# A change to a kernel

A Trainium2 kernel in raw Bass. Each change is traced through the code before it is run; then its result is given, and at the end why.

## The inputs

From the reference program:

~~~python
D_MODEL = 1024
BATCH = 1
SEQ = 1024
DEPTH = 1
CHUNK = 64
Q_BLOCK = 128
PLE_DIM = 256
D_FF = 4 * D_MODEL
EPS = 1e-6
GLA_HEADS = 4
GLA_DK = D_MODEL // 16
GLA_DV = D_MODEL // 8
GLA_GATE_RANK = 16
GLA_TAU = 16.0
GLA_WIDTH = GLA_HEADS * GLA_DV
MLA_HEADS = 8
MLA_NOPE = 64
MLA_ROPE = 32
MLA_V = 64
MLA_QK = MLA_NOPE + MLA_ROPE
MLA_Q_RANK = 256
MLA_KV_RANK = 128
MLA_WIDTH = MLA_HEADS * MLA_V
ROPE_THETA = 10000.0
D_MIX = GLA_WIDTH + MLA_WIDTH
IN_SPLITS = (GLA_HEADS * GLA_DK, GLA_HEADS * GLA_DK, GLA_WIDTH, GLA_GATE_RANK,
             GLA_WIDTH, MLA_Q_RANK, MLA_KV_RANK, MLA_ROPE)
D_IN = (GLA_HEADS * GLA_DK * 2 + GLA_WIDTH * 2 + GLA_GATE_RANK
        + MLA_Q_RANK + MLA_KV_RANK + MLA_ROPE)
CTX_LEN = 256
GRID_W = 64
N_MIXERS = 3
N_ATTN = (DEPTH + 2) // N_MIXERS
N_FNET = (DEPTH + 1) // N_MIXERS
N_RWKV = DEPTH // N_MIXERS
NORM_EPS = 1e-6
DA_HEADS = 8
DA_HEAD_DIM = D_MODEL // DA_HEADS // 2
ROPE_BASE = 10000.0
SUBLN_EPS = 1e-5
FN_GROUPS = 8
def setup_inputs(seed=0):
    out = dict(first_inputs(seed))
    for name, value in second_inputs(seed + 1).items():
        if name != "x":
            out[name + "_2"] = value
    return out
def setup_inputs(seed=0):
    import zlib
    import numpy as np
    out = dict(_drawn_inputs(seed))
    spreads = {}
    factors = {'gla_gate_b': 3.049,
     'mla_q_norm': 7.237,
     'mla_kv_norm': 3.843,
     'qk_norm_q': 6.832,
     'qk_norm_k': 6.745,
     'ple_norm': 4.795,
     'b_ple_gate': 4.874,
     'ctx_2': 8.0,
     'c_ctx_2': 7.507,
     'norm_gain_2': 8.0,
     'ada_b_2': 8.0,
     'final_gain_2': 7.722,
     'da_lam_q_2': 8.0,
     'da_lam_k_2': 8.0,
     'da_subln_gain_2': 22.15}
    for name, (base, spread) in spreads.items():
        noise = np.random.default_rng([zlib.crc32(name.encode()), seed]).standard_normal(out[name].shape)
        drawn = base * np.exp(spread * noise) if base else spread * noise
        out[name] = jnp.asarray(drawn.astype(out[name].dtype))
    for name, factor in factors.items():
        out[name] = (out[name] * factor).astype(out[name].dtype)
    return out
~~~

## The kernel

This version passes the check below. Parts that the changes do not touch are left out, as marked.

~~~python
from contextlib import ExitStack
import concourse.bass as bass
from concourse import mybir
F32 = mybir.dt.float32
F32R = mybir.dt.float32r
I32 = mybir.dt.int32
ALU = mybir.AluOpType
ACT = mybir.ActivationFunctionType
AX = mybir.AxisListType
P = 128
S = 1024
D = 1024
TT = S // P
KT = D // P
NCOL = 512
HALVES = S // NCOL
CTX = 256
CT = CTX // P
EPS = 1e-6
GH, GDK, GDV, GR = 4, 64, 128, 16
MH, MNOPE, MROPE, MV, MQK = 8, 64, 32, 64, 96
MQR, MKVR = 256, 128
DH, DD = 8, 64
D_FF = 4096
LAMBDA_INIT = 0.2
SLOTS = 4
RING = 4
class Tiles:
    def __init__(self):
        self.halves = [None, None]
    def __getitem__(self, at):
        rows, k, cols = at
        half, i = divmod(k, KT // 2)
        return self.halves[half][rows, i, cols]
class Chip:
    def __init__(self, nc, ctx):
        self.nc, self.ctx = nc, ctx
        self.used = []
        self.Xhi, self.Xlo = Tiles(), Tiles()
        self.out_stored = nc.alloc_semaphore("out_stored")
    def sb(self, name, shape, dt=F32, ctx=None):
        return (ctx or self.ctx).enter_context(self.nc.sbuf_tensor(name, shape, dt))
    def hold_x(self, name, ctx, halves=(0, 1)):
# ... lines 44 to 49 stand in the diff
        s = self.nc.alloc_semaphore(name)
        self.used.append(s)
        return s
    def renew_semaphores(self):
        nc, used = self.nc, self.used
        with nc.Block() as block:
            @block.gpsimd
            def _(pool):
                numbers = sorted(s.num for s in used)
                at = 0
                for i in range(1, len(numbers) + 1):
                    if i == len(numbers) or numbers[i] != numbers[i - 1] + 1:
                        nc.gpsimd.sem_clear(range(numbers[at], numbers[i - 1] + 1))
                        at = i
        for s in used:
            nc.release_semaphore(s)
        self.used = []
def constants(nc, chip, a):
# ... lines 68 to 75 left out
    with ExitStack() as ctx:
# ... lines 77 to 91 left out
class Weights:
    def __init__(self, chip, name, ctx, groups, done=None):
# ... lines 94 to 96 left out
        self.hi = c.sb(f"{name}_w_hi", [P, 2, KT, NCOL], F32R, ctx=ctx)
        self.lo = c.sb(f"{name}_w_lo", [P, 2, KT, NCOL], F32R, ctx=ctx)
# ... lines 99 to 104 left out
        self.first = [sum(len(x) for x in groups[:g]) for g in range(len(groups) + 1)]
# ... lines 106 to 108 left out
    def load_chunk(self, sp, n):
# ... lines 110 to 112 left out
        at = 0
        for piece in (ap if isinstance(ap, list) else [ap]):
            w = piece.shape[1]
            sp.dma_start(self.stage[:, n % SLOTS, at:at + w], piece).then_inc(self.loaded[n % SLOTS], 16)
            at += w
    def _loads(self, n):
        return sum(len(ap) if isinstance(ap, list) else 1 for m, (_, _, ap) in enumerate(self.chunks[:n + 1])
# ... lines 120 to 122 left out
        return sum(x.shape[1] for x in ap) if isinstance(ap, list) else ap.shape[1]
# ... lines 124 to 156 left out
def project_and_prepare(nc, chip, a, d):
# ... lines 158 to 178 left out
    RING = 4
# ... lines 180 to 182 left out
    with ExitStack() as ctx:
        sb = lambda n, s, dt=F32: c.sb("pp_" + n, s, dt, ctx=ctx)
        sem = lambda n: c.sem("pp_" + n, ctx)
        free = c.H[:].rearrange("p a n -> p (a n)")
        zc = free[:, 0:TT * ZW].rearrange("p (t n) -> p t n", t=TT)
        at = TT * ZW
# ... lines 189 to 195 left out
        with ExitStack() as early:
            rows = c.sb("pp_rows", [P, 4, D], ctx=early)
# ... lines 198 to 200 left out
        ring = sb("ring", [P, RING, NCOL])
# ... lines 202 to 222 left out
        v_hi, v_lo = sb("v_hi", [P, MH, MV], F32R), sb("v_lo", [P, MH, MV], F32R)
# ... lines 224 to 230 left out
        z_loaded = [sem(f"z_loaded{i}") for i in range(SLOTS)]
        w_loaded = [sem(f"w_loaded{i}") for i in range(2 * SLOTS)]
        w_hi_ready, w_lo_ready = sem("w_hi_ready"), sem("w_lo_ready")
        result_ready, copied, z_stored = sem("result_ready"), sem("copied"), sem("z_stored")
        stored = [sem(f"stored{i}") for i in range(RING)]
# ... lines 236 to 280 left out
        def _(sp):
            def load_z(k):
                r = slice(k * P, (k + 1) * P)
                if k >= SLOTS:
                    sp.wait_ge(w_lo_ready, k - SLOTS + 1)
                sp.dma_start(stage[:, k % SLOTS, 0:GR], w_in[r, g_low:g_r]).then_inc(z_loaded[k % SLOTS], 16)
                sp.dma_start(stage[:, k % SLOTS, GR:ZW], w_in[r, c_q:c_q + ZW - GR]).then_inc(z_loaded[k % SLOTS], 16)
            def load(g, k):
                sp.wait_ge(w_lo_ready, SLOTS + k // 2 + 1 if g == 1 else (g - 1) * KT + k + 1)
                sp.dma_start(piece_stage[:, k], w_in[k * P:(k + 1) * P, first_col[g]:first_col[g] + GW])\
                    .then_inc(w_loaded[k], 16)
            def load_x(t):
                if t >= 4:
                    sp.wait_ge(x_scaled, t - 3)
                sp.dma_start(rows[:, t % 4], a["x"][0, t * P:(t + 1) * P, :]).then_inc(x_loaded[t], 16)
# ... lines 296 to 310 left out
            for n, place in enumerate(u_rows):
                load_x(4 + n)
                sp.dma_start(w_f[:, n, 0:place.shape[1]], place).then_inc(u_loaded[n], 16)
# ... lines 314 to 316 left out
            def store_values(t):
                sp.wait_ge(v_lo_ready, t + 1)
                sp.dma_start(d["mv_hi"][:, t].rearrange("h p v -> p h v"), v_hi[:].bitcast(F32)).then_inc(v_out, 16)
                sp.dma_start(d["mv_lo"][:, t].rearrange("h p v -> p h v"), v_lo[:].bitcast(F32)).then_inc(v_out, 16)
# ... lines 321 to 349 left out
        def _(pool):
            def split_lo(g, k):
                raw, _, _ = staged(g, k)
                pool.wait_ge(w_hi_ready, g * KT + k + 1)
                nc.gpsimd.tensor_tensor(w_lo[:, k, columns(g)], raw, w_hi[:, k, columns(g)].bitcast(F32), ALU.subtract)\
                    .then_inc(w_lo_ready, 1)
# ... lines 356 to 406 left out
        def _(act):
            def split_hi(g, k):
                raw, arrived, count = staged(g, k)
                act.wait_ge(arrived, count)
                if g:
                    act.wait_ge(result_ready, first_out[max(g - 1, 1)])
                nc.scalar.activation(w_hi[:, k, columns(g)], raw, ACT.Copy).then_inc(w_hi_ready, 1)
            def split_up(n):
                act.wait_ge(u_loaded[n], 16)
                nc.scalar.activation(u_dst[n][0], w_f[:, n, 0:u_rows[n].shape[1]], ACT.Copy).then_inc(u_hi_ready, 1)
            def store(n):
                _, held, place = result(n)
                act.wait_ge(copied, n + 1)
                act.dma_start(place, held).then_inc(stored[n % RING], 16)
            def take(n):
                g, o = outs[n]
                act.wait_ge(result_ready, n + 1)
# ... lines 424 to 433 left out
                if n - first_out[1] >= RING:
                    act.wait_ge(stored[n % RING], 16 * stores_at(n - RING))
# ... lines 436 to 526 left out
            for i in range(RING):
                n = max(m for m in range(first_out[1], len(outs)) if m % RING == i)
                act.wait_ge(stored[i], 16 * stores_at(n))
# ... lines 530 to 688 left out
        def _(pe):
            def project(s):
# ... lines 691 to 698 left out
                for k in range(part * KT // parts, (part + 1) * KT // parts):
                    if o == 0:
                        pe.wait_ge(w_lo_ready, g * KT + k + 1)
# ... lines 702 to 713 left out
                if part == parts - 1:
                    last.then_inc(result_ready, 1)
# ... lines 716 to 777 left out
def gated_linear_attention(nc, chip, a, d):
    c = chip
    CH = 4
    UT = CH * P
    UNITS = [(h, p) for h in range(TT // CH) for p in range(GH // 2)]
# ... lines 783 to 785 left out
    CHUNKS = len(UNITS) * CH
    BLOCKS = ([(0, 0, P, 0, P)] + [(1, at, 64, 0, 64) for at in range(0, P, 64)] +
              [(NQ - 1, at, 32, 0, 32) for at in range(0, P, 32)] + [(2, at, 16, 16, 16) for at in range(0, P, 32)])
    with ExitStack() as ctx:
        sb = lambda n, s, dt=F32: c.sb("gla_" + n, s, dt, ctx=ctx)
        sem = lambda n: c.sem("gla_" + n, ctx)
# ... lines 792 to 813 left out
        on = sb("on", [P, 2, CH, 2 * GDV])
# ... lines 815 to 825 left out
        loaded, mask_loaded, v_loaded, gate_loaded = (
            sem(x) for x in ("loaded", "mask_loaded", "v_loaded", "gate_loaded"))
        qk_loaded = [sem(f"qk_loaded{i}") for i in range(2)]
# ... lines 829 to 849 left out
        def _(sp):
# ... lines 851 to 862 left out
            ):
                sp.dma_start(place, src).then_inc(s, 16)
# ... lines 865 to 886 left out
        def _(pool):
# ... lines 888 to 896 left out
            def prep(u, part):
                h, p = UNITS[u]
                kk = kT[:, p, h * UT:(h + 1) * UT]
                pool.wait_ge(qk_loaded[h], 32)
                if u >= 2 and part == 1:
                    pool.wait_ge(st_used, 2 * CH * (u - 1))
                for need, src, dst in ((), ((1, expo[:, 0], 0), (2, expo[:, 1], 1)), ((3, expo[:, 0], 2), (5, expn[:], 3)),
                                       ((7, expo[:, 1], 4),))[part]:
                    pool.wait_ge(exp_ready, 7 * u + need)
                    nc.gpsimd.tensor_tensor(ks[:, u % 2, dst], kk, src, ALU.mult).then_inc(k_used, 1)
# ... lines 907 to 919 left out
        def _(act):
            act.wait_ge(gl_turned, 1)
            nc.scalar.activation(glowT[:, 0:NCOL], banks[0][0:GR, :], ACT.Copy).then_inc(gl_ready, 1)
            nc.scalar.activation(glowT[:, NCOL:S], banks[1][0:GR, :], ACT.Copy).then_inc(gl_ready, 1)
# ... lines 924 to 965 left out
            def keys(n):
# ... lines 967 to 1007 left out
        def _(dve):
# ... lines 1009 to 1021 left out
            def prep(u, part):
# ... lines 1023 to 1025 left out
                dve.wait_ge(qk_loaded[h], 32)
                def decayed(i, need, src):
                    dve.wait_ge(exp_ready, 7 * u + need)
                    nc.vector.tensor_tensor(qs[:, par, i], qq, src, ALU.mult).then_inc(q_used, 1)
# ... lines 1030 to 1069 left out
            def advance(n):
# ... lines 1071 to 1074 left out
                for hd in range(2):
                    rows, cols = slice(64 * hd, 64 * hd + 64), slice(GDV * hd, GDV * (hd + 1))
# ... lines 1077 to 1138 left out
        def _(pe):
# ... lines 1140 to 1153 left out
            def scores(n):
# ... lines 1155 to 1165 left out
                for lv, at, n_s, ahead, n_t in BLOCKS:
                    at_s, at_t = i * P + at, i * P + at + ahead
                    for hd in range(2):
                        rows = slice(64 * hd, 64 * hd + 64)
# ... lines 1170 to 1229 left out
            pe.wait_ge(v_loaded, 16)
# ... lines 1231 to 1245 left out
def latent_attention(nc, chip, a, d):
    c = chip
    HEADS_OUT = GH * GDV // P
    QT = S // P
    PER = QT // 2
    U = MH * PER
    G = U // 2
    KB = QT + 1
    CHUNKS = 3
    BUF = 4
# ... lines 1256 to 1262 left out
        cut = (late + 1) // 2
# ... lines 1264 to 1269 left out
        for base, place, keys in ((W, 0, QT - r), (0, QT - r, r + 2)):
# ... lines 1271 to 1275 left out
    with ExitStack() as ctx:
        sb = lambda n, s, dt=F32: c.sb("ma_" + n, s, dt, ctx=ctx)
        sem = lambda n: c.sem("ma_" + n, ctx)
        q_hi, q_lo = sb("q_hi", [MQK, 2, S], F32R), sb("q_lo", [MQK + 1, 2, S], F32R)
        k_hi, k_lo = sb("k_hi", [MQK + 1, 2, S], F32R), sb("k_lo", [MQK, 2, S], F32R)
        v = sb("v", [P, 2, TT, 2, MV], F32R)
        prob = sb("prob", [P, BUF, KB * P])
        pT_hi, pT_lo = sb("pT_hi", [P, 2, KB + 1, W], F32R), sb("pT_lo", [P, 2, KB + 1, W], F32R)
        o_low, o_sum = sb("o_low", [MV, NCOL]), sb("o_sum", [P, NCOL])
        low_score, sums, inv = (sb(x, [P, U, 2]) for x in ("low_score", "sums", "inv"))
# ... lines 1286 to 1290 left out
        qk_loaded, v_loaded = [[sem(f"{x}{i}") for i in range(2)] for x in ("qk_loaded", "v_loaded")]
# ... lines 1292 to 1309 left out
        def _(sp):
            for h in range(MH):
                if h >= 2:
                    sp.wait_ge(scored, 2 * PER * (h - 1))
                for place, src in ((q_hi[:, h % 2], d["mqk_hi"][0, h]), (k_hi[0:MQK, h % 2], d["mqk_hi"][1, h]),
                                   (k_lo[:, h % 2], d["mqk_lo"][1, h]), (q_lo[0:MQK, h % 2], d["mqk_lo"][0, h])):
                    sp.dma_start(place.bitcast(F32), src).then_inc(qk_loaded[h % 2], 16)
                if h >= 2:
                    sp.wait_ge(o_ready, 2 * (h - 1))
                for place, src in ((v[:, h % 2, :, 0], d["mv_hi"][h].rearrange("t p v -> p t v")),
                                   (v[:, h % 2, :, 1], d["mv_lo"][h].rearrange("t p v -> p t v"))):
                    sp.dma_start(place.bitcast(F32), src).then_inc(v_loaded[h % 2], 16)
                if h == 1:
                    sp.dma_start(c.H[:], a["x"][0].rearrange("(t p) n -> p t n", p=P)).then_inc(x_loaded, 16)
            for i in range(2):
                for place, at in ((c.mod_bias[:, i], 0), (mod_scale[:, i], D)):
                    sp.dma_start(place, d["mod_row"][i, at:at + D].rearrange("(k p) -> p k", p=P)).then_inc(mod_loaded, 16)
# ... lines 1327 to 1354 left out
        def _(pe):
            pe.wait_ge(mask_copied, 4)
            def score(u, z):
                h = u // PER
                s = h % 2
                qt, blocks, _ = parts(u)[z]
                if u % PER == 0 and z == 0:
                    pe.wait_ge(qk_loaded[s], 64 * (h // 2 + 1))
# ... lines 1363 to 1367 left out
                keys = blocks * P
                tile = score_tile(u, z)
                for at in range(0, keys, NCOL):
                    end = min(at + NCOL, keys)
# ... lines 1372 to 1391 left out
            def values(n):
# ... lines 1393 to 1395 left out
                if half == 0:
                    pe.wait_ge(lo_ready, CHUNKS * n)
                    if g:
                        pe.wait_ge(o_sum_ready, g)
                    if 2 * g % PER == 0:
                        pe.wait_ge(v_loaded[s], 32 * (h // 2 + 1))
# ... lines 1402 to 1427 left out
        def _(act):
# ... lines 1429 to 1434 left out
            def exp(u, z):
                _, blocks, first = parts(u)[z]
                act.wait_ge(low_score_ready, 2 * u + z + 1)
                if u >= BUF:
                    act.wait_ge(turned, CHUNKS * (u - BUF + 1))
# ... lines 1440 to 1442 left out
            def high(u, i):
                m = CHUNKS * u + i
                _, blocks, place, b = chunk(u, i)
# ... lines 1446 to 1475 left out
        def _(dve):
# ... lines 1477 to 1481 left out
            def invert(u):
                dve.wait_ge(exp_ready, 2 * u + 2)
                nc.vector.reciprocal(inv[:, u], sums[:, u]).then_inc(inv_ready, 1)
            def low(u, i):
                m = CHUNKS * u + i
                _, blocks, place, b = chunk(u, i)
# ... lines 1488 to 1515 left out
def residual_to_differential(nc, chip, a, d):
# ... lines 1517 to 1529 left out
    DP_AT = PROJ2_AT + PK
# ... lines 1531 to 1534 left out
    DPG = len(GROUPS)
    CHUNKS = DP_AT + DPG * KT
# ... lines 1537 to 1545 left out
    N = len(outs)
    done_at = [sum(x[0] <= p for x in outs) for p in range(DPG)]
    first_of = [sum(x[0] < p for x in outs) for p in range(DPG)]
    ropes = [n for n in range(N) if outs[n][1] in ("q", "k")]
# ... lines 1550 to 1552 left out
    has_low = [x[1] != "z" for x in outs]
    lows_upto = [sum(has_low[:n + 1]) for n in range(N)]
# ... lines 1555 to 1560 left out
    with ExitStack() as ctx:
        sb = lambda n, s, dt=F32: c.sb("rm_" + n, s, dt, ctx=ctx)
        sem = lambda n: c.sem("rm_" + n, ctx)
# ... lines 1564 to 1570 left out
        with ExitStack() as early:
            h_hi, h_lo = (c.sb(f"rm_h_{x}", [P, FT, S], F32R, ctx=early) for x in ("hi", "lo"))
        with ExitStack() as middle:
            ple = lambda n, s, dt=F32: c.sb("rm_" + n, s, dt, ctx=middle)
            pT_hi, pT_lo = ple("pT_hi", [P, PK, S], F32R), ple("pT_lo", [P, PK, S], F32R)
            proj_hi, proj_lo = ple("proj_hi", [P, PK, NCOL], F32R), ple("proj_lo", [P, PK, NCOL], F32R)
            bias, logit = ple("bias", [P, D]), ple("logit", [P, 2, NCOL])
        ctx_hi, ctx_lo = (c.sb(f"ctx_{x}", [P, KT, CTX], F32R, ctx=ctx) for x in ("hi", "lo"))
# ... lines 1579 to 1593 left out
        w_hi_ready, w_lo_ready = sem("w_hi_ready"), sem("w_lo_ready")
# ... lines 1595 to 1603 left out
        gate_ready, proj_ready, logit_ready, sig_ready, mul_ready, ple_added, full_ready = (
            sem(x) for x in ("gate_ready", "proj_ready", "logit_ready", "sig_ready", "mul_ready", "ple_added", "full_ready"))
        ctx_loaded = [sem(f"ctx_loaded{j}") for j in range(CT)]
        dsem = lambda n: c.sem("dp_" + n, ctx)
        result_ready = dsem("result_ready")
        copied, roped, product_ready, sine_ready = dsem("copied"), dsem("roped"), dsem("product_ready"), dsem("sine_ready")
# ... lines 1610 to 1615 stand in the diff
                half, k = divmod(n, KT)
                return w_out[k * P:(k + 1) * P, half * NCOL:(half + 1) * NCOL]
            if n < GATE_AT:
                g, x = divmod(n - MLP_AT, 2 * KT)
                which, k = divmod(x, KT)
                if which == 0:
# ... lines 1622 to 1630 left out
            cols = slice(half * NCOL, (half + 1) * NCOL)
# ... lines 1632 to 1647 left out
        tok_of = lambda t: slice(t * P, (t + 1) * P)
        cols_of = lambda half: slice(half * NCOL, (half + 1) * NCOL)
# ... lines 1650 to 1655 left out
        def columns(n):
            _, kind, f, at = outs[n]
            return slice(S, S + CTX) if kind == "context" else cols_of(at)
        width = lambda n: CTX if outs[n][1] == "context" else NCOL
        def stored_before(engine, n):
            if n >= 2:
                engine.wait_ge(stored[n % 2], 16 * sum(1 + has_low[m] for m in range(n % 2, n, 2)))
# ... lines 1663 to 1668 left out
        def _(sp):
            def load(n):
                if n >= SLOTS:
                    sp.wait_ge(w_lo_ready, n - SLOTS + 1)
                sp.dma_start(stage[:, n % SLOTS], rows(n)).then_inc(loaded[n % SLOTS], 16)
# ... lines 1674 to 1702 left out
            def store(n):
                p, kind, f, at = outs[n]
                i = n % 2
                for part, t in enumerate((out_hi, out_lo)[:1 + has_low[n]]):
# ... lines 1707 to 1709 left out
                    if kind == "v":
                        held = held.rearrange("p (h n) -> p h n", h=4)
                        place = d[("dv_hi", "dv_lo")[part]][h:h + 4, :, at, :].rearrange("h p n -> p h n")
                    elif kind == "q":
                        place = d["dq"][h, part, :, columns(n)]
                    elif kind == "z":
                        place = d["dz"][h, :, columns(n)]
                    else:
                        place = d[("dk_hi", "dk_lo")[part]][h].rearrange("z p s -> (z p) s")[:, columns(n)]
                    sp.dma_start(place, held).then_inc(stored[i], 16)
            for n in range(N):
                p = outs[n][0]
                m = dp_chunk(p + 1, n - first_of[p] + 2)
                if n - first_of[p] < KT and m < CHUNKS:
# ... lines 1724 to 1728 left out
                if n == FT + KT - 1:
                    load_context(1)
                if n in rope_index:
                    if rope_index[n] in changes:
                        load_table(rope_index[n])
# ... lines 1734 to 1742 stand in the diff
                hi, lo = parts(n)
                pool.wait_ge(w_hi_ready, n + 1)
                if n >= DP_AT and sorted_columns((n - DP_AT) // KT):
                    for b in range(2):
                        last = nc.gpsimd.tensor_tensor(pair_member(lo, b, True), pair_member(stage[:, n % SLOTS], b, False),
                                                       pair_member(hi, b, True).bitcast(F32), ALU.subtract)
                    last.then_inc(w_lo_ready, 1)
                    return
                nc.gpsimd.tensor_tensor(lo, stage[:, n % SLOTS], hi.bitcast(F32), ALU.subtract).then_inc(w_lo_ready, 1)
# ... lines 1752 to 1769 left out
            def shifted_low(t):
                for b in range(2):
                    pool.wait_ge(full_ready, 2 * t + b + 1)
                    hi, lo = ((ctx_hi, ctx_lo) if t >= TT else (c.Xhi.halves[b], c.Xlo.halves[b]))
                    ks = slice(4 * b, 4 * b + 4) if t >= TT else slice(0, 4)
                    tok = tok_of(t - TT if t >= TT else t)
                    nc.gpsimd.tensor_tensor(lo[:, ks, tok], full[b].rearrange("p (k n) -> p k n", n=P),
                                            hi[:, ks, tok].bitcast(F32), ALU.subtract).then_inc(x_lo_ready[2], 1)
# ... lines 1778 to 1797 left out
            for n in range(dp_chunk(3, 0), CHUNKS):
                split_lo(n)
        @block.scalar
        def _(act):
            def split(n):
                act.wait_ge(loaded[n % SLOTS], 16 * (n // SLOTS + 1))
                hi, _ = parts(n)
# ... lines 1805 to 1807 left out
                elif p >= 2:
                    act.wait_ge(result_ready, done_at[p - 2])
                if p >= 0 and sorted_columns(p):
                    for b in range(2):
                        last = nc.scalar.activation(pair_member(hi, b, True), pair_member(stage[:, n % SLOTS], b, False),
# ... lines 1813 to 1815 left out
                nc.scalar.activation(hi, stage[:, n % SLOTS], ACT.Copy).then_inc(w_hi_ready, 1)
# ... lines 1817 to 1880 left out
            def copy(n):
                r = rope_index[n]
                act.wait_ge(result_ready, n + 1)
# ... lines 1884 to 1888 left out
            def high(n):
# ... lines 1890 to 1892 left out
                else:
                    act.wait_ge(result_ready, n + 1)
# ... lines 1895 to 1944 left out
        def _(dve):
# ... lines 1946 to 2048 left out
            def rotate(n):
                r = rope_index[n]
                i = r % 2
                dve.wait_ge(table_loaded, 32 * (1 + sum(y <= r for y in changes)))
# ... lines 2053 to 2058 left out
            def low(n):
                dve.wait_ge(hi_ready, n + 1)
                stored_before(dve, n)
                lo, hi = (t[:, n % 2, 0:width(n)] for t in (out_lo, out_hi))
# ... lines 2063 to 2065 left out
                else:
                    nc.vector.tensor_tensor(lo, source(n), hi, ALU.subtract).then_inc(lo_ready, 1)
# ... lines 2068 to 2075 left out
        def _(pe):
# ... lines 2077 to 2086 left out
            def by_tile(bank, t, slot, signal, first=None):
                product(nc, bank[:], [((c.Xhi[:, k, tok_of(t)], c.Xlo[:, k, tok_of(t)]),
                                       (w_hi[:, slot, k], w_lo[:, slot, k])) for k in range(KT)], NCOL, signal,
                        (lambda k: pe.wait_ge(w_lo_ready, first + k + 1)) if first is not None else None)
# ... lines 2091 to 2097 left out
            for g in range(G):
                for o in range(UP):
# ... lines 2100 to 2107 left out
                    product(nc, up_bank[n % 3][:],
                            [((w_hi[:, 0, k, f * P:(f + 1) * P], w_lo[:, 0, k, f * P:(f + 1) * P]),
                              (c.Xhi[:, k, cols_of(h)], c.Xlo[:, k, cols_of(h)])) for k in range(KT)], NCOL, up_ready,
                            (lambda k: pe.wait_ge(w_lo_ready, up_chunk(g, k) + 1)) if o == 0 else None)
                    if n == 0:
                        turn(0, TT - 1)
                for o in range(DOWN):
# ... lines 2115 to 2124 left out
                    product(nc, down_bank[n % 5][:],
# ... lines 2126 to 2128 left out
                            (lambda j: pe.wait_ge(w_lo_ready, down_chunk(g, HALVES * j + half) + 1)) if o < HALVES else None)
# ... lines 2130 to 2145 left out
            def project(n):
# ... lines 2147 to 2154 left out
                product(nc, proj_bank[n % 2][:],
                        [((pT_hi[:, k, tok_of(t)], pT_lo[:, k, tok_of(t)]), (proj_hi[:, k], proj_lo[:, k]))
                         for k in range(PK)], NCOL, proj_ready,
                        (lambda k: pe.wait_ge(w_lo_ready, proj_chunk(half, k) + 1)) if t == 0 else None)
# ... lines 2159 to 2172 left out
            def result(n):
                p, kind, f, at = outs[n]
                if n >= NBANK:
# ... lines 2176 to 2178 left out
                    elif has_low[m]:
# ... lines 2180 to 2196 left out
                product(nc, dp_bank[n % NBANK][:, 0:width(n)], terms, width(n), result_ready,
                        (lambda k: pe.wait_ge(w_lo_ready, dp_chunk(p, k) + 1)) if n == first_of[p] else None)
            pe.wait_ge(x_lo_ready[2], TT)
            for n in range(N):
# ... lines 2201 to 2210 left out
def differential_attention(nc, chip, a, d):
    c = chip
    K = S + CTX
    KB = K // P
    QT = S // P
    N = DH * QT
    CHUNKS = -(-KB // 4)
    BUF = 4
    PIECES = [(at, min(at + NCOL, K)) for at in range(0, K, NCOL)]
    STEPS = range(-3, N + 2)
    HALF = (range(0, KB // 2), range(KB // 2, KB))
# ... lines 2222 to 2242 stand in the diff
        inv_ready, ratio_ready, rest_scaled, prob_ready = (
            sem(x) for x in ("inv_ready", "ratio_ready", "rest_scaled", "prob_ready"))
        turned, hi_ready, lo_ready = sem("turned"), sem("hi_ready"), sem("lo_ready")
        o_ready, o_copied, o_added = sem("o_ready"), sem("o_copied"), sem("o_added")
        o_stored = [sem(f"o_stored{i}") for i in range(2)]
        block = ctx.enter_context(nc.Block())
        turn_bank = lambda i: bank_a if i == 0 else bank_b
        def bank_a_read(engine, n):
            p, half = divmod(n - 3, 2)
# ... lines 2252 to 2286 stand in the diff
        def _(pe):
            def score(n, z):
                h, qt = divmod(n, QT)
                s = h % 2
                if qt == 0:
                    if h == 0:
                        pe.wait_ge(z_loaded[z], 16 * 6)
                    elif z == 0:
                        pe.wait_ge(qk_loaded[s], 16 * 12 * ((h + 1) // 2 if s else h // 2))
                if n:
# ... lines 2297 to 2304 stand in the diff
                    pe.wait_ge(prob_ready, n + 1)
                    if n >= 3:
                        bank_a_read(pe, n)
                elif i == 2:
                    pe.wait_ge(lo_ready, CHUNKS * n + 2)
                elif n:
                    pe.wait_ge(lo_ready, CHUNKS * n)
                for j in range(4 * i, min(4 * i + 4, KB)):
                    last = nc.tensor.transpose(turn_bank(i)[:, (j % 4) * P:(j % 4 + 1) * P],
                                               prob[:, n % BUF, 0, j * P:(j + 1) * P], c.ident[:])
                last.then_inc(turned, 1)
            def values(n):
# ... lines 2317 to 2319 left out
                if half == 0:
                    if pair == 0:
                        pe.wait_ge(v_loaded[s], 32 * (h // 2 + 1))
                if n < N:
                    pe.wait_ge(lo_ready, CHUNKS * n + 1)
                else:
                    pe.wait_ge(lo_ready, CHUNKS * N)
# ... lines 2327 to 2333 stand in the diff
            for n in STEPS:
                if 0 <= n < N:
                    turn(n, 0)
                    turn(n, 1)
                if n + 3 < N:
                    score(n + 3, 0)
                if n >= 2:
                    values(n)
                if 0 <= n < N:
                    turn(n, 2)
                if n + 3 < N:
                    score(n + 3, 1)
        @block.scalar
        def _(act):
            act.wait_ge(lam_summed, 1)
            nc.scalar.activation(lam_exp[:], lam_sum[:], ACT.Exp).then_inc(lam_exped, 1)
            def exp(n, z):
                act.wait_ge(low_score_ready, 2 * n + z + 1)
                if n >= BUF:
                    act.wait_ge(turned, CHUNKS * (n - BUF + 1))
                nc.scalar.activation(prob[:, n % BUF, z], scores[z][:, 0:K], ACT.Exp, scale=-1.0,
                                     bias=low_score[:, n, z:z + 1], accum_out=sums[:, n, z:z + 1])\
                    .then_inc(exp_ready, 1)
            def high(n, i):
                j, e = 4 * i, min(4 * i + 4, KB)
                act.wait_ge(turned, CHUNKS * n + i + 1)
                if i == 0 and n % 2 == 0 and n >= 4:
                    act.wait_ge(o_ready, n - 2)
                nc.scalar.activation(aT_hi[:, n // 2 % 2, j:e, (n % 2) * P:(n % 2 + 1) * P],
                                     turn_bank(i)[:, 0:(e - j) * P].rearrange("p (j q) -> p j q", q=P),
                                     ACT.Copy).then_inc(hi_ready, 1)
            def out(n):
# ... lines 2366 to 2370 left out
                nc.scalar.activation(o_sb[:, m % 2, 2 * i * P:2 * (i + 1) * P], bank_a[:, 0:2 * P], ACT.Copy)\
                    .then_inc(o_copied, 1)
            for n in STEPS:
                if 0 <= n < N:
                    high(n, 0)
                    high(n, 1)
                if 0 <= n + 2 < N:
# ... lines 2378 to 2380 left out
                if 0 <= n < N:
                    high(n, 2)
                if n + 3 < N:
                    exp(n + 3, 0)
        @block.gpsimd
        def _(pool):
            for n in range(N):
                pool.wait_ge(ratio_ready, n + 1)
                p0, p1 = prob[:, n % BUF, 0], prob[:, n % BUF, 1]
                nc.gpsimd.tensor_scalar(p1, p1, ratio[:, n:n + 1], 1.0, ALU.mult, ALU.mult).then_inc(rest_scaled, 1)
# ... lines 2391 to 2393 left out
        def _(dve):
            dve.wait_ge(lam_loaded, 32)
            nc.vector.tensor_tensor(lam_prod[:], lam_in[:, 0], lam_in[:, 1], ALU.mult).then_inc(lam_step, 1)
            dve.wait_ge(lam_step, 1)
            nc.vector.tensor_reduce(out=lam_sum[:], in_=lam_prod[:], op=ALU.add, axis=AX.X).then_inc(lam_summed, 1)
# ... lines 2399 to 2403 left out
            def row_min(n, z):
                dve.wait_ge(scored, 2 * n + z + 1)
                nc.vector.tensor_reduce(out=low_score[:, n, z:z + 1], in_=scores[z][:, 0:K], op=ALU.min,
                                        axis=AX.X).then_inc(low_score_ready, 1)
            def weigh(n):
                dve.wait_ge(exp_ready, 2 * n + 2)
                nc.vector.reciprocal(inv[:, n:n + 1], sums[:, n, 1:2]).then_inc(inv_ready, 1)
                dve.wait_ge(inv_ready, n + 1)
                nc.vector.tensor_scalar(ratio[:, n:n + 1], inv[:, n:n + 1], sums[:, n, 0:1], lam[:], ALU.mult, ALU.mult)\
                    .then_inc(ratio_ready, 1)
            def low(n, i):
                j, e = 4 * i, min(4 * i + 4, KB)
                dve.wait_ge(hi_ready, CHUNKS * n + i + 1)
                q = slice((n % 2) * P, (n % 2 + 1) * P)
                nc.vector.tensor_tensor(aT_lo[:, n // 2 % 2, j:e, q],
                                        turn_bank(i)[:, 0:(e - j) * P].rearrange("p (j q) -> p j q", q=P),
                                        aT_hi[:, n // 2 % 2, j:e, q].bitcast(F32), ALU.subtract).then_inc(lo_ready, 1)
            def add(n):
# ... lines 2422 to 2426 left out
                nc.vector.tensor_tensor(o, bank_a[:, 0:2 * P], o, ALU.add).then_inc(o_added, 1)
# ... lines 2428 to 2441 left out
def head_norm_project(nc, chip, a, d, out):
# ... lines 2443 to 2448 left out
    N = HALVES * DH
    PACK = 4
    ZS = 4
    with ExitStack() as ctx:
        sb = lambda n, s, dt=F32: c.sb("hp_" + n, s, dt, ctx=ctx)
        sem = lambda n: c.sem("hp_" + n, ctx)
# ... lines 2455 to 2460 left out
        rows = sb("rows", [PACK, PACK, P])
# ... lines 2462 to 2472 left out
        z_loaded = [sem(f"z_loaded{i}") for i in range(ZS)]
# ... lines 2474 to 2476 left out
        result_ready, gated, added, norm_summed, mean_ready, rstd_ready, out_ready = (
            sem(x) for x in ("result_ready", "gated", "added", "norm_summed", "mean_ready", "rstd_ready", "out_ready"))
# ... lines 2479 to 2483 left out
        def _(sp):
# ... lines 2485 to 2488 left out
            def load_z(n):
# ... lines 2490 to 2492 left out
                sp.dma_start(z[:, n % ZS], d["dz"][h, :, half * NCOL:(half + 1) * NCOL]).then_inc(z_loaded[n % ZS], 16)
# ... lines 2494 to 2509 left out
            sp.wait_ge(y_ready, N - 2)
# ... lines 2511 to 2517 left out
        def _(pool):
# ... lines 2519 to 2521 left out
            def by_z(n):
                pool.wait_ge(scaled, n + 1)
                pool.wait_ge(z_loaded[n % ZS], 16 * (n // ZS + 1))
# ... lines 2525 to 2585 left out
        def _(pe):
# ... lines 2587 to 2611 left out
            def by_head(half, h):
# ... lines 2613 to 2615 left out
                for i in range(QT2):
# ... lines 2617 to 2622 left out
                    if h == DH - 1:
                        last.then_inc(result_ready, 1)
# ... lines 2625 to 2656 left out
        def _(dve):
# ... lines 2658 to 2660 left out
            nc.vector.tensor_copy(rows[:], c.ident[0:PACK, 0:PACK].unsqueeze(2).to_broadcast([PACK, PACK, P]))\
# ... lines 2662 to 2670 left out
            def low(n):
                half, h = divmod(n, DH)
                cols = slice(half * NCOL, (half + 1) * NCOL)
# ... lines 2674 to 2676 left out
            def add(n):
                half, g, t = outs[n]
                cols = slice(g * NCOL, (g + 1) * NCOL)
                dve.wait_ge(result_ready, n + 1)
# ... lines 2681 to 2704 left out
            low(N - 1)
# ... lines 2706 to 2715 left out
def program(nc, a, out):
    with ExitStack() as ctx:
        ctx.enter_context(nc.allow_non_contiguous_dma(reason="gains and transposed results"))
        c = Chip(nc, ctx)
        def scratch(name, shape):
            return nc.dram_tensor(name, shape, F32, kind="Internal").ap()
        d = {
            "zc": scratch("zc", [TT, P, GR]), "gqk": scratch("gqk", [4, P, S]),
            "gv": scratch("gv", [TT, P, NCOL]), "gr": scratch("gr", [TT, P, NCOL]),
            "mqk_hi": scratch("mqk_hi", [2, MH, MQK, S]), "mqk_lo": scratch("mqk_lo", [2, MH, MQK, S]),
            "mv_hi": scratch("mv_hi", [MH, TT, P, MV]), "mv_lo": scratch("mv_lo", [MH, TT, P, MV]),
            "dq": scratch("dq", [DH, 2, P, S]),
            "dk_hi": scratch("dk_hi", [DH, 2, DD, S + CTX]), "dk_lo": scratch("dk_lo", [DH, 2, DD, S + CTX]),
            "dv_hi": scratch("dv_hi", [DH, P, TT + CT, P]), "dv_lo": scratch("dv_lo", [DH, P, TT + CT, P]),
            "dz": scratch("dz", [DH, P, S]), "do": scratch("do", [DH, P, S]),
# ... lines 2731 to 2736 stand in the diff
        with ExitStack() as x_ctx:
            c.hold_x("xa", x_ctx, halves=(0,))
            gated_linear_attention(nc, c, a, d)
            c.hold_x("xb", x_ctx, halves=(1,))
            c.renew_semaphores()
# ... lines 2742 to 2748 stand in the diff
            c.hold_x("x2", x_ctx)
            head_norm_project(nc, c, a, d, out)
_INS = ["x", "p", "positions", "attn_norm", "w_in", "gla_gate_w2", "gla_gate_b", "gla_out_norm", "mla_q_norm",
        "mla_w_uq", "mla_kv_norm", "mla_w_ukv", "qk_norm_q", "qk_norm_k", "w_out", "mlp_norm", "w_mlp_up",
        "w_mlp_down", "ple_norm", "w_ple_gate", "b_ple_gate", "w_ple_proj", "c_2", "ctx_2", "c_ctx_2",
        "norm_gain_2", "ada_w_2", "ada_b_2", "final_gain_2", "da_w_in_2", "da_lam_q_2", "da_lam_k_2",
        "da_subln_gain_2", "da_w_out_2"]
def shape_constants():
    import numpy as np
    f = np.float32
    inv = (f(10000.0) ** (-np.arange(0, MROPE, 2, dtype=f) / f(MROPE))).astype(f)
    n = np.arange(S)
# ... lines 2761 to 2765 left out
    return {"inv_freq": inv[None], "da_cos": feature_rows(cos, cos), "da_sin": feature_rows(-sin, sin),
            "gla_causal": (s <= t).astype(f)}
def kernel(**inputs):
# ... lines 2769 to 2773 left out
    for name, array in [(n, inputs[n]) for n in _INS] + list(shape_constants().items()):
        array = np.ascontiguousarray(array)
        arrays[f"in_{name}"] = array
        args[name] = nc.dram_tensor(f"in_{name}", array.shape, mybir.dt.from_np(array.dtype),
                                    kind="ExternalInput").ap()
    out = nc.dram_tensor("out", (1, S, D), F32, kind="ExternalOutput").ap()
# ... lines 2780 to 2782 left out
~~~

## The check

Each version is built for the chip and then run in the instruction-level simulator with its race detector on. The run must end, and the outputs must be finite and agree with the reference within bounds. A version can fail by a data race, a semaphore race, a deadlock, NaN or inf, wrong values, a read of memory that it has not written, or a refusal by the build. The simulator fills memory that was never written with NaN and refuses most reads of bytes that still belong to an earlier tile. The race detector takes semaphore waits and drains, with what follows from them, as order. Queue order serves between TensorE's matmuls and transposes, except in the row-tile case below; on another engine it does not order a compute instruction's write after an earlier compute instruction's read, whatever the distance. It also counts as data races, when nothing orders them, two engines on one PSUM bank and 32-partition quadrant, reads included; two matmuls from different row tiles of one tiling mode into one bank and quadrant; and two Pool instructions in which different Q7 cores both read or both write the same 16 partitions, the cores being counted from each operand's start partition. A wait on an engine's compute instruction covers its earlier compute instructions. Most reads of SBUF or PSUM bytes last written under another tensor's name are refused, padding included.

## Change 1, to the kernel above

~~~diff
--- before.py
+++ after.py
@@ -44,6 +44,38 @@
         for i in halves:
             self.Xhi.halves[i] = self.sb(f"{name}_hi{i}", [P, KT // 2, S], F32R, ctx)
             self.Xlo.halves[i] = self.sb(f"{name}_lo{i}", [P, KT // 2, S], F32R, ctx)
+    def place_differential(self):
+        keys = S + CTX
+        with ExitStack() as ctx:
+            sb = lambda name, shape, dt=F32: self.sb("da_" + name, shape, dt, ctx)
+            sb("sums_place", [P, DH * TT, 2])
+            prob, aT_lo = sb("prob", [P, 4, 2, keys]), sb("aT_lo", [P, 2, keys // P, 2 * P], F32R)
+            low_score, inv, ratio = sb("low_score", [P, DH * TT, 2]), sb("inv", [P, DH * TT]), sb("ratio", [P, DH * TT])
+            lam_in, lam_prod = sb("lam_in", [P, 2, 2, DD]), sb("lam_prod", [P, 2, DD])
+            sb("space_a", [P, 256])
+            q0 = sb("q0", [P, 2, S], F32R)
+            k_hi0, v_hi0 = sb("k_hi0", [P, 2, keys], F32R), sb("v_hi0", [P, keys // P, P], F32R)
+            sb("space_b", [P, 256])
+            q1, v_hi1 = sb("q1", [P, 2, S], F32R), sb("v_hi1", [P, keys // P, P], F32R)
+            sb("space_c", [P, 768])
+            k_lo0, v_lo0 = sb("k_lo0", [P, 2, keys], F32R), sb("v_lo0", [P, keys // P, P], F32R)
+            k_hi1, k_lo1 = sb("k_hi1", [P, 2, keys], F32R), sb("k_lo1", [P, 2, keys], F32R)
+            v_lo1 = sb("v_lo1", [P, keys // P, P], F32R)
+            aT_hi = sb("aT_hi", [P, 2, keys // P, 2 * P], F32R)
+            o_sb = sb("o_sb", [P, 2, NCOL])
+        self.da = dict(prob=prob, aT_lo=aT_lo, aT_hi=aT_hi, low_score=low_score, inv=inv, ratio=ratio, lam_in=lam_in,
+                       lam_prod=lam_prod, o_sb=o_sb, q=(q0, q1), k_hi=(k_hi0, k_hi1), k_lo=(k_lo0, k_lo1),
+                       v_hi=(v_hi0, v_hi1), v_lo=(v_lo0, v_lo1))
+    def load_head(self, sp, d, h, z, signal):
+        q, k_hi, k_lo = (self.da[x][h % 2] for x in ("q", "k_hi", "k_lo"))
+        hi, lo = d["dk_hi"][h, z], d["dk_lo"][h, z]
+        rows = slice(z * DD, (z + 1) * DD)
+        for place, src in ((q[0:DD, z], d["dq"][h, 0, rows]), (q[DD:P, z], d["dq"][h, 1, rows]),
+                           (k_hi[0:DD, z], hi), (k_hi[DD:P, z], hi), (k_lo[0:DD, z], lo), (k_lo[DD:P, z], lo)):
+            sp.dma_start(place.bitcast(F32), src).then_inc(signal, 16)
+    def load_values(self, sp, d, h, signal):
+        for place, src in ((self.da["v_hi"][h % 2], d["dv_hi"][h]), (self.da["v_lo"][h % 2], d["dv_lo"][h])):
+            sp.dma_start(place[:].bitcast(F32), src).then_inc(signal, 16)
     def banks(self, name, ctx, n=8):
         return [ctx.enter_context(self.nc.psum_tensor(f"{name}{i}", [P, NCOL], F32)) for i in range(n)]
     def sem(self, name, ctx):
@@ -1610,6 +1642,7 @@
         hi_ready, lo_ready, table_loaded = dsem("hi_ready"), dsem("lo_ready"), dsem("table_loaded")
         swap_loaded = [dsem(f"swap_loaded{i}") for i in range(2)]
         stored = [dsem(f"stored{i}") for i in range(2)]
+        c.z_loaded, c.v_loaded = [[dsem(f"{x}{i}") for i in range(2)] for x in ("z_loaded", "v_loaded")]
         block = ctx.enter_context(nc.Block())
         def rows(n):
             if n < MLP_AT:
@@ -1734,9 +1767,18 @@
                     swap(n)
                 if n >= 1:
                     store(n - 1)
+                if n == done_at[-2]:
+                    sp.wait_ge(result_ready, n)
+                    sp.wait_ge(w_lo_ready, CHUNKS)
+                    for i in range(2):
+                        sp.wait_ge(stored[i], 16 * sum(1 + has_low[m] for m in range(i, n, 2)))
+                for z in range(2):
+                    if n == done_at[-2] + 1 + z:
+                        c.load_head(sp, d, 0, z, c.z_loaded[z])
+                if n == done_at[-2] + 3:
+                    c.load_values(sp, d, 0, c.v_loaded[0])
             store(N - 1)
-            for i in range(2):
-                sp.wait_ge(stored[i], 16 * sum(1 + has_low[m] for m in range(i, N, 2)))
+        c.dp_stored = [(stored[i], 16 * sum(1 + has_low[m] for m in range(i, N, 2))) for i in range(2)]
         @block.gpsimd
         def _(pool):
             def split_lo(n):
@@ -2222,21 +2264,17 @@
     with ExitStack() as ctx:
         sb = lambda n, s, dt=F32: c.sb("da_" + n, s, dt, ctx=ctx)
         sem = lambda n: c.sem("da_" + n, ctx)
-        q = sb("q", [P, 2, 2, S], F32R)
-        k_hi, k_lo = sb("k_hi", [P, 2, 2, K], F32R), sb("k_lo", [P, 2, 2, K], F32R)
-        v_hi, v_lo = sb("v_hi", [P, 2, KB, P], F32R), sb("v_lo", [P, 2, KB, P], F32R)
-        prob = sb("prob", [P, BUF, 2, K])
-        aT_hi, aT_lo = sb("aT_hi", [P, 2, KB, 2 * P], F32R), sb("aT_lo", [P, 2, KB, 2 * P], F32R)
-        low_score, inv, ratio = sb("low_score", [P, N, 2]), sb("inv", [P, N]), sb("ratio", [P, N])
+        sb("place", [P, 43136])
+        q, k_hi, k_lo, v_hi, v_lo = (c.da[x] for x in ("q", "k_hi", "k_lo", "v_hi", "v_lo"))
+        prob, aT_hi, aT_lo = (c.da[x] for x in ("prob", "aT_hi", "aT_lo"))
+        low_score, inv, ratio = (c.da[x] for x in ("low_score", "inv", "ratio"))
         sums = c.da_sums
-        lam_in, lam_prod = sb("lam_in", [P, 2, 2, DD]), sb("lam_prod", [P, 2, DD])
+        lam_in, lam_prod, o_sb = (c.da[x] for x in ("lam_in", "lam_prod", "o_sb"))
         lam_sum, lam_exp, lam = sb("lam_sum", [P, 2]), sb("lam_exp", [P, 2]), sb("lam", [P, 1])
-        o_sb = sb("o_sb", [P, 2, NCOL])
         scores = [ctx.enter_context(nc.psum_tensor(f"da_scores{i}", [P, 3 * NCOL], F32)) for i in range(2)]
         bank_a, bank_b = c.banks("da_turn", ctx, 2)
-        z_loaded = [sem(f"z_loaded{i}") for i in range(2)]
+        z_loaded, v_loaded = c.z_loaded, c.v_loaded
         qk_loaded = [sem(f"qk_loaded{i}") for i in range(2)]
-        v_loaded = [sem(f"v_loaded{i}") for i in range(2)]
         lam_loaded, lam_step, lam_summed, lam_exped = (
             sem("lam_loaded"), sem("lam_step"), sem("lam_summed"), sem("lam_exped"))
         scored, low_score_ready, exp_ready = sem("scored"), sem("low_score_ready"), sem("exp_ready")
@@ -2252,35 +2290,22 @@
             engine.wait_ge(o_added if half else o_copied, p + 1)
         @block.sync
         def _(sp):
-            def load_qk(h, z, signal):
-                s = h % 2
-                hi, lo = d["dk_hi"][h, z], d["dk_lo"][h, z]
-                rows = slice(z * DD, (z + 1) * DD)
-                for place, src in ((q[0:DD, s, z], d["dq"][h, 0, rows]), (q[DD:P, s, z], d["dq"][h, 1, rows]),
-                                   (k_hi[0:DD, s, z], hi), (k_hi[DD:P, s, z], hi),
-                                   (k_lo[0:DD, s, z], lo), (k_lo[DD:P, s, z], lo)):
-                    sp.dma_start(place.bitcast(F32), src).then_inc(signal, 16)
-            def load_v(h):
-                s = h % 2
-                for place, src in ((v_hi[:, s], d["dv_hi"][h]), (v_lo[:, s], d["dv_lo"][h])):
-                    sp.dma_start(place.bitcast(F32), src).then_inc(v_loaded[s], 16)
-            load_qk(0, 0, z_loaded[0])
-            load_qk(0, 1, z_loaded[1])
             sp.dma_start(lam_in[:, 0], a["da_lam_q_2"].to_broadcast([P, 2, DD])).then_inc(lam_loaded, 16)
             sp.dma_start(lam_in[:, 1], a["da_lam_k_2"].to_broadcast([P, 2, DD])).then_inc(lam_loaded, 16)
-            load_v(0)
-            load_qk(1, 0, qk_loaded[1])
-            load_qk(1, 1, qk_loaded[1])
-            load_v(1)
+            c.load_head(sp, d, 1, 0, qk_loaded[1])
+            c.load_head(sp, d, 1, 1, qk_loaded[1])
+            c.load_values(sp, d, 1, v_loaded[1])
+            for signal, count in c.dp_stored:
+                sp.wait_ge(signal, count)
             for m in range(N // 4):
                 h, half = divmod(m, 2)
                 sp.wait_ge(o_added, 2 * (m + 1))
                 sp.dma_start(d["do"][h, :, half * NCOL:(half + 1) * NCOL], o_sb[:, m % 2]).then_inc(o_stored[m % 2], 16)
                 if half and h + 2 < DH:
                     sp.wait_ge(scored, 2 * QT * (h + 1))
-                    load_qk(h + 2, 0, qk_loaded[h % 2])
-                    load_qk(h + 2, 1, qk_loaded[h % 2])
-                    load_v(h + 2)
+                    c.load_head(sp, d, h + 2, 0, qk_loaded[h % 2])
+                    c.load_head(sp, d, h + 2, 1, qk_loaded[h % 2])
+                    c.load_values(sp, d, h + 2, v_loaded[h % 2])
             for i in range(2):
                 sp.wait_ge(o_stored[i], 16 * (N // 8))
         @block.tensor
@@ -2297,8 +2322,8 @@
                     pe.wait_ge(exp_ready, 2 * n + z - 1)
                 for at, end in PIECES:
                     for i, k in enumerate((k_hi, k_lo)):
-                        last = nc.tensor.matmul(scores[z][:, at:end], q[:, s, z, qt * P:(qt + 1) * P],
-                                                k[:, s, z, at:end], start=(i == 0), stop=(i == 1))
+                        last = nc.tensor.matmul(scores[z][:, at:end], q[s][:, z, qt * P:(qt + 1) * P],
+                                                k[s][:, z, at:end], start=(i == 0), stop=(i == 1))
                 last.then_inc(scored, 1)
             def turn(n, i):
                 if i == 0:
@@ -2327,7 +2352,7 @@
                     bank_a_read(pe, n)
                 for j in HALF[half]:
                     for x, y in ((v_hi, aT_hi), (v_hi, aT_lo), (v_lo, aT_hi)):
-                        last = nc.tensor.matmul(bank_a[:, 0:2 * P], x[:, s, j], y[:, p % 2, j],
+                        last = nc.tensor.matmul(bank_a[:, 0:2 * P], x[s][:, j], y[:, p % 2, j],
                                                 start=(j == HALF[half][0] and x is v_hi and y is aT_hi),
                                                 stop=(j == HALF[half][-1] and x is v_lo))
                 last.then_inc(o_ready, 1)
@@ -2731,6 +2756,7 @@
             "mod_row": scratch("mod_row", [2, 3 * D]),
         }
         constants(nc, c, a)
+        c.place_differential()
         with ExitStack() as x_ctx:
             c.hold_x("x1", x_ctx)
             project_and_prepare(nc, c, a, d)
@@ -2742,7 +2768,6 @@
             latent_attention(nc, c, a, d)
             c.renew_semaphores()
             residual_to_differential(nc, c, a, d)
-        c.renew_semaphores()
         c.da_sums = c.sb("da_sums", [P, DH * TT, 2])
         differential_attention(nc, c, a, d)
         with ExitStack() as x_ctx:
~~~

### Trace

1. Hunks in order.
- `place_differential` allocates the `da_*` tensors in a stack that closes at once, so only their addresses remain. `load_head` and `load_values` add six and two DMAs.
- The residual stage gains `c.z_loaded` and `c.v_loaded` (two each).
- Its SP loop gains waits at `n == done_at[-2]` and the head 0 loads after it. The final waits on `stored` leave the block and become the list `c.dp_stored`.
- The differential stage takes its buffers from `c.da` and reserves `sb("place", [P, 43136])`. SP loads lambda and head 1, waits on `c.dp_stored`, then enters the output loop.
- PE indexing becomes `q[s][:, z, ...]`, `k[s]`, `x[s][:, j]`.
- `program` calls `place_differential` after `constants` and drops one `renew_semaphores`.

2. Layout, in fp32 words per partition from the common base. sums_place ends at 128, prob at 10368, aT_lo at 15488, low_score at 15616, inv at 15680, ratio at 15744, lam_in at 16000, lam_prod at 16128, space_a at 16384. q0 ends at 18432, k_hi0 at 20992, v_hi0 at 22272, space_b at 22528. q1 ends at 24576, v_hi1 at 25856, space_c at 26624. k_lo0 ends at 29184, v_lo0 at 30464, k_hi1 at 33024, k_lo1 at 35584, v_lo1 at 36864, aT_hi at 41984, o_sb at 43008.

3. Is this covered in the later stage? `da_sums` takes 0..128 and `place` takes 128..43264, so every buffer up to 43008 is inside, and lam_sum, lam_exp and lam fall behind 43264. `da_sums` coincides with `sums_place`, which nobody uses. All sizes are multiples of 32 bytes. The cover holds.

4. Space. 43264 words are 173056 bytes. With `c.H` (8192 words, 32768 bytes) the sum is 205824 bytes. The Trainium skill's SBUF page gives about 208 KiB usable, so about 7,000 bytes remain for constants and the three lambda tensors. The constants are left out, so the sum cannot be completed. The visible ones (an identity, `mod_bias`) are small.

5. What lies under head 0's buffers in the residual stage? The X tiles are four of 4096 words, 0..16384, and head 0's loads start exactly there. The `rm_` allocations are left out, but the sizes fit a stage of 4 x 512 words (16384..18432), w_hi slots at 18432 and 22528, and w_lo slots at 26624 and 30720. Head 0 would then touch the stage and slot 0 of both.

6. Are those free? `sp.wait_ge(w_lo_ready, CHUNKS)` covers every stage read, since Pool's low split follows ACT's high split. `sp.wait_ge(result_ready, n)` with n = done_at[-2] covers PE's reads for all groups but the last. The split's wait on `done_at[p - 2]` shows that slots alternate, and eight groups of 512 columns would put the last in slot 1. That fits; GROUPS itself is left out.

7. Can the new SP waits lock? Chunks of group p+1 are issued during group p, `dp_chunk(p + 1, n - first_of[p] + 2)`, so by done_at[-2] all last-group loads have been issued if the group before has at least six results. Results up to n - 1 need only stores already issued. Eight results in the last group would reach the `+ 3` trip. No cycle appears.

8. DRAM reads of head 0. `store(n - 1)` has been issued, and the waits count m in range(i, n, 2), so every output before the last group has landed. Head 0's q, k and v are ready if the last group is not theirs. The same waits serve head 1, since four heads share one group of 512 columns.

9. Counts. `z_loaded[z]` gets 6 x 16 = 96, awaited as 16 * 6. `v_loaded[0]` reaches 32 for h = 0 and 64 for h = 2, awaited as 32 * (h // 2 + 1). `qk_loaded[1]` gets 192 at h = 1, and `qk_loaded[0]` gets 192 at h = 2. Without the renewal these semaphores keep their values, as intended. The new names carry the prefix `dp_` and do not collide.

10. PE operands: `q[s][:, z, qt*P:...]` is [P, 128] out of [P, 2, S], `k[s][:, z, at:end]` comes out of [P, 2, K], and `v[s][:, j]` out of [P, KB, P]. The shapes equal the old ones. Bytes are written and read under the same names.

11. The removed waits. Formerly SP stayed in the residual block until both `stored` semaphores were full. `store(N - 1)` issues DMAs that read `out_hi` (and `out_lo` if the kind has a low part), and the block now ends with those and up to one more result's stores in flight. The DMA page states that data has landed, and so been read, only at the full completion increment; SP finishing its block says nothing about a DMA it issued.

12. Who overwrites the `out_*` bytes? The new waits stand on SP alone, behind head 1's loads: `c.load_head(sp, d, 1, ...)` writes q1, k_hi1 and k_lo1, and `load_values` writes v_hi1 and v_lo1, before `for signal, count in c.dp_stored`. ACT, DVE and PE never wait on `c.dp_stored`. ACT's `exp` starts from `z_loaded` through `scored` and `low_score_ready`; `high(0, 0)` writes aT_hi at 36864..41984 after `turned`; `out` writes o_sb. Nothing in those chains goes through `dp_stored`.

13. Where can `out_hi` and `out_lo` lie? X, the stage and the weights take 0..34816. `early` and `middle` are released, so ctx_hi and ctx_lo (2048 each) lie at 34816..38912, and the tables and out buffers follow. At [P, 2, NCOL] they take 1024 words each. The end of SBUF beyond `c.H` is at 53248 - 8192 = 45056 less constants, so both cannot lie wholly above 43264. The range 36864..43008 is covered without a gap by aT_hi and o_sb, both written during head 0. Their allocation is left out, so the exact overlap is an inference. An escape exists only if the last group has no low part (kind z) and `out_hi` lies high enough to miss lam_sum too.

14. Could the block's end order it? It would bring the engines together, but an unfinished SP store remains outside. The passing code waited explicitly at that spot.

15. Weighing. Head 0's early loads, the counts and the shapes close. The open place is the write-after-read between the last residual stores and the first writers of the differential stage. A race on the `out_*` bytes, against ACT's aT_hi or o_sb or against head 1's loads, is the likeliest failure. Next comes a tight space sum. A pass would need the out buffers outside everything written early.

Verdict before the run: it fails with a data race (chance of passing: 42 in 100).

### Result

The version failed with a data race.

~~~text
RaceCondition: Single-core race (core 0)
WRITE(da_k_lo1) without proper synchronization with prior op READ(rm_act_r) that updates dp_stored0 to 1088, but this WRITE only waited on dp_stored0 >= 1056 since its last clear or decrement (8 increments before that are not counted). Both are SDMA packets (numbered per (queue, engine) ring, over the whole run, in the order their producers registered them): prior is packets on HWDGE queue of SP (qSPDynamicHW) engines 0,1,2,3,4,5,6,7,8,9,10,11,12,13,14,15 (#743 on engine 0); current is packets on HWDGE queue of SP (qSPDynamicHW) engines 0,1,2,3,4,5,6,7,8,9,10,11,12,13,14,15 (#758 on engine 0): [cut]
Prior Instruction I-8470 :  SP DMACopy wait:S[dp_lo_ready]>=59 out=[dt.float32@dv_lo_set+656384:[[1280, 128], [163840, 4], [1, 128]]] in=[dt.float32@rm_act_r_set:[[1024, 128], [128, 4], [1, 128]]] queue=qSPDynamicHW mode=Copy oob_is_err=True cce_op=AluOpType.bypass single_packet=False ant_dge_precooked=True  update:S[dp_stored0]+=16
Current Instruction I-18758 :  SP DMACopy out=[dt.float32@da_k_lo1_set+1280:[[2560, 64], [1, 1280]]] in=[dt.float32@dk_lo_set+245760:[[1280, 64], [1, 1280]]] queue=qSPDynamicHW mode=Copy oob_is_err=True cce_op=AluOpType.bypass single_packet=False ant_dge_precooked=False  update:S[da_qk_loaded1]+=16
~~~

## Trying a fix

Steps 11 and 12 found it. The write to da_k_lo1 is head 1's z = 1 load by c.load_head(sp, d, 1, 1, qk_loaded[1]); the prior read of rm_act_r is a dv_lo store raising dp_stored0 to 1088, with only 1056 waited. The c.dp_stored waits must precede SP's loads.

~~~diff
--- before.py
+++ after.py
@@ -2291,4 +2291,6 @@
         @block.sync
         def _(sp):
+            for signal, count in c.dp_stored:
+                sp.wait_ge(signal, count)
             sp.dma_start(lam_in[:, 0], a["da_lam_q_2"].to_broadcast([P, 2, DD])).then_inc(lam_loaded, 16)
             sp.dma_start(lam_in[:, 1], a["da_lam_k_2"].to_broadcast([P, 2, DD])).then_inc(lam_loaded, 16)
@@ -2296,6 +2298,4 @@
             c.load_head(sp, d, 1, 1, qk_loaded[1])
             c.load_values(sp, d, 1, v_loaded[1])
-            for signal, count in c.dp_stored:
-                sp.wait_ge(signal, count)
             for m in range(N // 4):
                 h, half = divmod(m, 2)
~~~

SP's loads now follow the last stores' full counts. DVE starts on lam_loaded, ACT on DVE's lam_summed, and Pool on ratio_ready, so their SBUF writes follow too, aT_hi included; PE may score head 0 early but writes only PSUM. Head 0's early loads stay. No count or space total changes, and the stores depend on nothing in this stage, so no lock appears. The remaining risk is a hidden fault in later left-out code. Chance of passing: 86 in 100.

The patched version passed the check.

The run confirms that waiting on `c.dp_stored` ahead of SP's loads cures the fault; the patched version was not run on a chip. The try also puts the lambda loads behind the waits, so DVE and, through it, ACT and Pool start after the last stores. It gives up their overlap with those stores, as well as head 1's. Whether ACT's or DVE's writes needed that order was not tested alone.

## Why change 1 failed

The rule rests on the Trainium skill's DMA page: on one ring an earlier descriptor has finished reading when a later one completes, but a DMA's packets spread over several engines, and nothing orders packets on different engines. Where the two do not share a ring, a wait for the store's full count gives the order: at that count all its bytes have been read. Before the change, SP's waits on `stored` after `store(N - 1)` held the residual block open until then, ahead of every engine's work in the next stage.

On a chip nothing holds the load back until the store has read its bytes, so `dv_lo` could receive head 1 keys. Chip harm is not run.

The trace in hindsight. The trace's forecast was right. Steps 11 and 12 decided it.

Step 13 is false in placing things: "ctx_hi and ctx_lo (2048 each) lie at 34816..38912, and the tables and out buffers follow". The message has `rm_act_r`, the bytes being stored, overlapping `da_k_lo1`, which step 2 puts at 33024..35584, below 38912. Steps 5, 6 and 13 rested on left-out allocations.

The result settles step 13's escape: the last stores include kind v with a low part. Step 15 ranked ACT's writes beside head 1's loads; the run reports a load. Step 4's space doubt closes, since the program was built and ran.

To carry over. When the final DMA completion waits of one stage are deferred into the next, check that they stand before the first write, on every engine, to bytes those DMAs still read. A later DMA on the same queue needs them too, unless each of its writes is on the same ring as the earlier read of those bytes.
